# A change to a kernel

A Trainium2 kernel in raw Bass. Each change is traced through the code before it is run; then its result is given, and at the end why.

## The inputs

From the reference program:

~~~python
D_MODEL = 1024
BATCH = 1
SEQ = 256
DEPTH = 1
DEC_BATCH = 1
DEC_SEQ = 2048
PAST_LEN = 256
GRID_W = 64
GLA_HEADS = 4
GLA_DK = 64
GLA_DV = 128
GLA_LOWRANK = 16
GLA_GATE_NORM = 16.0
GLA_CHUNK = 64
ATT_HEADS = 8
ATT_KV_HEADS = 2
HEAD_DIM = 64
ROPE_AXIS_DIM = HEAD_DIM // 2
ROPE_THETA = 10000.0
Q_BLOCK = 128
D_FF = -(-8 * D_MODEL // (3 * 256)) * 256
N_MOD = 6
EPS = 1e-6
SPLIT_SIZES = (GLA_HEADS * GLA_DK, GLA_HEADS * GLA_DK, GLA_HEADS * GLA_DV, GLA_HEADS * GLA_DV,
               2 * GLA_LOWRANK, ATT_HEADS * HEAD_DIM, ATT_KV_HEADS * HEAD_DIM, ATT_KV_HEADS * HEAD_DIM)
D_IN_PROJ = sum(SPLIT_SIZES)
D_MIX = GLA_HEADS * GLA_DV + ATT_HEADS * HEAD_DIM
kernel_name = 'hybrid_gla_gqa_prefix_dit_step'
F32 = jnp.float32
_drawn_inputs = setup_inputs
def setup_inputs(seed: int = 0) -> dict:
    key = jax.random.key(seed)
    ks = jax.random.split(key, 24)
    nrm = jax.random.normal
    D = D_MODEL
    return {
        'x_prompt': nrm(ks[0], (BATCH, SEQ, D), F32),
        'x_sample': nrm(ks[1], (DEC_BATCH, DEC_SEQ, D), F32),
        'cache_k': nrm(ks[2], (DEC_BATCH, DEPTH, PAST_LEN, ATT_KV_HEADS, HEAD_DIM), F32),
        'cache_v': nrm(ks[3], (DEC_BATCH, DEPTH, PAST_LEN, ATT_KV_HEADS, HEAD_DIM), F32),
        'state_gla_fwd': nrm(ks[4], (DEC_BATCH, DEPTH, GLA_HEADS, GLA_DK, GLA_DV), F32),
        'state_gla_bwd': nrm(ks[5], (DEC_BATCH, DEPTH, GLA_HEADS, GLA_DK, GLA_DV), F32),
        'c': nrm(ks[6], (DEC_BATCH, D), F32),
        'c_ctx': nrm(ks[7], (D,), F32),
        'ada_w': nrm(ks[8], (DEPTH, D, N_MOD * D), F32) * D ** -0.5,
        'ada_b': nrm(ks[9], (DEPTH, N_MOD * D), F32) * 0.02,
        'norm1_g': 1.0 + 0.02 * nrm(ks[10], (DEPTH, D), F32),
        'norm2_g': 1.0 + 0.02 * nrm(ks[11], (DEPTH, D), F32),
        'w_in': nrm(ks[12], (DEPTH, D, D_IN_PROJ), F32) * D ** -0.5,
        'w_gk2': nrm(ks[13], (DEPTH, 2, GLA_LOWRANK, GLA_HEADS * GLA_DK), F32) * GLA_LOWRANK ** -0.5,
        'b_gk2': nrm(ks[14], (DEPTH, 2, GLA_HEADS * GLA_DK), F32) * 0.1,
        'gla_norm_g': 1.0 + 0.02 * nrm(ks[15], (DEPTH, GLA_DV), F32),
        'q_norm_g': 1.0 + 0.02 * nrm(ks[16], (DEPTH, HEAD_DIM), F32),
        'k_norm_g': 1.0 + 0.02 * nrm(ks[17], (DEPTH, HEAD_DIM), F32),
        'w_out': nrm(ks[18], (DEPTH, D_MIX, D), F32) * D_MIX ** -0.5,
        'w_ffn1': nrm(ks[19], (DEPTH, D, D_FF), F32) * D ** -0.5,
        'w_ffn3': nrm(ks[20], (DEPTH, D, D_FF), F32) * D ** -0.5,
        'w_ffn2': nrm(ks[21], (DEPTH, D_FF, D), F32) * D_FF ** -0.5,
        'final_g': 1.0 + 0.02 * nrm(ks[22], (D,), F32),
    }
def setup_inputs(seed=0):
    import zlib
    import numpy as np
    out = dict(_drawn_inputs(seed))
    spreads = {}
    factors = {'cache_k': 8.0,
     'cache_v': 8.0,
     'state_gla_fwd': 42.384,
     'state_gla_bwd': 41.289,
     'norm1_g': 3.301,
     'norm2_g': 12.319,
     'gla_norm_g': 7.974,
     'q_norm_g': 8.0,
     'k_norm_g': 8.142,
     'final_g': 7.956}
    for name, (base, spread) in spreads.items():
        noise = np.random.default_rng([zlib.crc32(name.encode()), seed]).standard_normal(out[name].shape)
        drawn = base * np.exp(spread * noise) if base else spread * noise
        out[name] = __import__('jax').numpy.asarray(drawn.astype(out[name].dtype))
    for name, factor in factors.items():
        out[name] = (out[name] * factor).astype(out[name].dtype)
    return out
~~~

## The kernel

This version passes the check below. Parts that the changes do not touch are left out, as marked.

~~~python
from contextlib import ExitStack
import numpy as np
import concourse.bass as bass
from concourse import mybir
F32 = mybir.dt.float32
F32R = mybir.dt.float32r
U32 = mybir.dt.uint32
ALU = mybir.AluOpType
ACT = mybir.ActivationFunctionType
AX = mybir.AxisListType
P = 128
D_MODEL = 1024
KC = D_MODEL // P
T_LAT = 2048
T_CTX = 256
PAST = 256
N_LAT = T_LAT // P
N_CTX = T_CTX // P
NT = N_LAT + N_CTX
GH = 4
DK = 64
DV = 128
LR = 16
AH = 8
KVH = 2
HD = 64
D_GLA = 2 * GH * DK + 2 * GH * DV + 2 * LR
D_ATT = AH * HD + 2 * KVH * HD
D_FF = 2816
NF = D_FF // P
EPS = 1e-6
CH = 64
# ... lines 33 to 37 left out
def wait(eng, sem, value):
    if not (isinstance(value, int) and value <= 0):
        eng.wait_ge(sem, value)
class Step:
    def __init__(self, half, par, static):
        self.half, self.par, self.static = half, par, static
# ... lines 44 to 53 left out
        for par in range(2):
# ... lines 55 to 59 left out
def bc(ap, axis, n):
    a = ap.unsqueeze(axis)
    shape = list(a.shape)
    shape[axis] = n
    return a.to_broadcast(shape)
class Names:
    pass
class Phase:
    def __init__(self, nc, stack, name):
        self.nc, self.stack, self.name = nc, stack, name
        self.s = Names()
        self.handles = []
        stack.callback(self.clear)
    def semaphores(self, names):
        new = [self.nc.alloc_semaphore(name=f"{self.name}_{n}") for n in names.split()]
        self.handles += new
        return new
# ... lines 77 to 79 left out
    def sb(self, name, shape, dt=F32):
        return self.stack.enter_context(self.nc.sbuf_tensor(f"{self.name}_{name}", shape, dt))
    def ps(self, name, cols=512):
        return self.stack.enter_context(self.nc.psum_tensor(f"{self.name}_{name}", [P, cols], F32))
def modulation(nc, g):
    NCH = N_MOD * D_MODEL // 512
    with ExitStack() as stack:
        ph = Phase(nc, stack, "mod")
        s = ph.s
        (s.rows, s.w0, s.w1, s.silu, s.tr, s.cT, s.acc, s.bias, s.out, s.back, s.mtr, s.mT, s.done) = ph.semaphores(
            "rows w0 w1 silu tr cT acc bias out back mtr mT done")
# ... lines 91 to 104 left out
        with nc.Block() as block:
# ... lines 106 to 148 left out
            def _(dve):
# ... lines 150 to 153 left out
                with dve.Fori(0, NCH // 2) as i:
                    for par in range(2):
                        dve.wait_ge(s.acc, i * 2 + (par + 1))
                        cols = bass.ds(i * 1024 + par * 512, 512)
# ... lines 158 to 168 left out
class Front:
    def __init__(self, ph, s, g, norm, used):
        self.s, self.g, self.norm, self.used = s, g, norm, used
        (s.x0, s.x1, s.sq, s.ms, s.rstd, s.xn, s.tr, s.hT, s.hi, s.split) = ph.semaphores("x0 x1 sq ms rstd xn tr hT hi split")
# ... lines 173 to 178 left out
        self.hi = ph.sb("hi", [P, 2, KC, P], F32R)
        self.lo = ph.sb("lo", [P, 2, KC, P], F32R)
        self.p_tr = ph.ps("p_tr", 1024)
    def load(self, sp, T):
        t, half, par = T
        wait(sp, self.s.tr, t - 1)
        src = self.g.x_tile(t)
        sp.dma_start(self.x[:, par, :], src).then_inc([self.s.x0, self.s.x1][par], 16)
    def squares(self, act, T):
        t, half, par = T
# ... lines 189 to 192 left out
        t, half, par = T
# ... lines 194 to 198 left out
        t, half, par = T
        pool.wait_ge(self.s.ms, t + 1)
        pool.tensor_tensor(self.rstd[:, par, :], self.ms[:, par, :], self.g.neg_half[:, 0:1], ALU.pow).then_inc(self.s.rstd, 1)
    def transpose(self, pe, T):
        t, half, par = T
        pe.wait_ge(self.s.xn, t + 1)
        wait(pe, self.s.hT, t)
        for k in range(KC):
            last = pe.transpose(self.p_tr[:, k * P:(k + 1) * P], self.x[:, par, k * P:(k + 1) * P], self.g.ident[:, :])
        last.then_inc(self.s.tr, 1)
    def modulate(self, act, T):
        t, half, par = T
# ... lines 211 to 213 left out
        for k in range(KC):
            last = act.activation(self.hT[:, k, :], self.p_tr[:, k * P:(k + 1) * P], ACT.Identity,
                                  bias=self.g.lnp[:, self.norm, c, 1, k:k + 1], scale=self.g.lnp[:, self.norm, c, 0, k:k + 1])
        last.then_inc(self.s.hT, 1)
    def split(self, dve, T):
        t, half, par = T
# ... lines 220 to 224 left out
def load_split_weights(ph, s, w_dram, n_k, cols, w_hi, w_lo, stage):
    (s.w0, s.w1, s.w_hi, s.w_lo) = ph.semaphores("w0 w1 w_hi w_lo")
    def sp_part(sp):
        for k in range(n_k):
            wait(sp, s.w_lo, k - 1)
            sp.dma_start(stage[:, k % 2, 0:cols], w_dram[k * P:(k + 1) * P, :]).then_inc([s.w0, s.w1][k % 2], 16)
    def act_part(act):
        for k in range(n_k):
            act.wait_ge([s.w0, s.w1][k % 2], 16 * (k // 2 + 1))
            act.activation(w_hi[:, k, :], stage[:, k % 2, 0:cols], ACT.Copy).then_inc(s.w_hi, 1)
    def dve_part(dve):
        for k in range(n_k):
            dve.wait_ge(s.w_hi, k + 1)
            dve.tensor_tensor(w_lo[:, k, :], stage[:, k % 2, 0:cols], w_hi[:, k, :].bitcast(F32), ALU.subtract).then_inc(s.w_lo, 1)
    return sp_part, act_part, dve_part
def split_product(pe, out, parts, first, last):
    (ah, al), (bh, bl) = parts
# ... lines 242 to 247 stand in the diff
        ph = Phase(nc, stack, "qkv")
        s = ph.s
        (s.gain, s.gmul, s.rope0, s.rope1, s.mq, s.mkv, s.eq, s.ekv, s.psq, s.ssh, s.msh, s.rsh, s.cs, s.qn, s.m1, s.m2,
         s.rot, s.hq, s.lo_q, s.hk, s.lo_k, s.vhi, s.vlo, s.ptr, s.eptr, s.eptk, s.qout0, s.qout1, s.cache) = ph.semaphores(
            "gain gmul rope0 rope1 mq mkv eq ekv psq ssh msh rsh cs qn m1 m2 rot hq lo_q hk lo_k vhi vlo ptr eptr eptk qout0 qout1 cache")
        fr = Front(ph, s, g, 0, s.mkv)
        w_hi = ph.sb("w_hi", [P, KC, D_ATT], F32R)
# ... lines 255 to 257 left out
        gain = ph.sb("gain", [P, 2, NH, HD])
# ... lines 259 to 268 left out
        rot = ph.sb("rot", [P, 2, NH, HD])
        qhl = ph.sb("qhl", [P, AH, 2, HD], F32R)
        khl = ph.sb("khl", [P, KVH, 4, HD], F32R)
        qT = ph.sb("qT", [P, 2, AH, P], F32R)
        p_q = [ph.ps("p_q0"), ph.ps("p_q1")]
        p_kv = ph.ps("p_kv")
        p_t = ph.ps("p_t", 1536)
# ... lines 276 to 279 left out
        with nc.Block() as block:
            @block.sync
            def _(sp):
                q_g, k_g = g.q_norm_g, g.k_norm_g
                half = HD // 4
                with nc.allow_non_contiguous_dma(reason="gains"):
                    for n, gg in enumerate((q_g, k_g)):
                        sp.dma_start(gsrc[:, 2 * n, :], gg.to_broadcast([P, HD])).then_inc(s.gain, 16)
                        for a in range(2):
                            for h in range(2):
                                src = gg[:, (2 * a + 1 - h) * half:(2 * a + 2 - h) * half].to_broadcast([P, half])
# ... lines 291 to 312 left out
            def _(act):
                w_act(act)
                def step(U):
# ... lines 316 to 330 left out
                    if T := U.at(4):
                        t, hf, par = T
                        act.wait_ge(s.ptr, t + 1)
                        if isinstance(t, int) and t < 2:
                            pass
                        else:
                            act.wait_ge([s.qout0, s.qout1][par], hf * 16)
                        act.activation(qT[:, par], p_t[:, 0:AH * P].rearrange("p (h q) -> p h q", h=AH), ACT.Copy).then_inc(s.eptr, 1)
                        kt = key_tile(t)
                        col = kt * P
                        act.activation(g.keysT[:, :, :, bass.ds(col, P)],
                                       p_t[:, AH * P:(AH + 4) * P].rearrange("p (g a q) -> p g a q", g=KVH, a=2), ACT.Copy).then_inc(s.eptk, 1)
                steps(act, 4, step)
# ... lines 344 to 349 stand in the diff
                    last = dve.tensor_copy(gain[:, n, AH:NH, :], bc(gsrc[:, 2 + n, :], 1, KVH))
                last.then_inc(s.gmul, 1)
                w_dve(dve)
                def step(U):
                    if T := U.at(0):
                        fr.normalise(dve, T)
                    if T := U.at(1):
                        fr.split(dve, T)
                    if T := U.at(3):
# ... lines 359 to 364 left out
                        src = qkv[:, par, NH * HD:D_ATT].rearrange("p (g d) -> p g d", g=KVH)
# ... lines 366 to 372 left out
                        dve.tensor_tensor(v_here[:, :, HD:2 * HD], src, v_here[:, :, 0:HD].bitcast(F32), ALU.subtract).then_inc(s.vlo, 1)
                        dve.wait_ge(s.qn, t + 1)
                        dve.wait_ge(s.cs, t + 1)
                        dve.tensor_tensor(m1[:, :, :], qn[:, :, :], cs[:, 0], ALU.mult).then_inc(s.m1, 1)
                        dve.wait_ge(s.m1, t + 1)
                        dve.wait_ge(s.m2, t + 1)
                        dve.tensor_tensor(rot[:, par], m1[:, :, :], m2[:, :, :], ALU.add).then_inc(s.rot, 1)
                        dve.wait_ge(s.rot, t + 1)
                        wait(dve, s.ptr, t)
                        dve.tensor_copy(qhl[:, :, 0, :], rot[:, par, 0:AH, :]).then_inc(s.hq, 1)
                        dve.tensor_copy(khl[:, :, 0:2, :], bc(rot[:, par, AH:NH, :], 2, 2)).then_inc(s.hk, 1)
# ... lines 384 to 391 stand in the diff
                pool.wait_ge(s.gmul, 1)
                def step(U):
                    if T := U.at(0):
                        fr.root(pool, T)
                    if T := U.at(3):
                        t, hf, par = T
# ... lines 398 to 400 left out
                        pool.tensor_tensor(cs[:, 0], gain[:, 0], bc(rope[:, par, 0, :], 1, NH), ALU.mult)
                        pool.tensor_tensor(cs[:, 1], gain[:, 1], bc(rope[:, par, 1, :], 1, NH), ALU.mult).then_inc(s.cs, 1)
# ... lines 403 to 413 left out
            def _(pe):
                pe.wait_ge(s.w_lo, KC)
                def step(U):
# ... lines 417 to 431 left out
                    if T := U.at(3):
# ... lines 433 to 437 left out
                        for h in range(AH):
                            pe.transpose(p_t[:, h * P:(h + 1) * P], qhl[:, h].rearrange("p a d -> p (a d)").bitcast(F32), g.ident[:, :])
                        for n in range(4):
                            last = pe.transpose(p_t[:, (AH + n) * P:(AH + n + 1) * P],
                                                khl[:, n // 2, 2 * (n % 2):2 * (n % 2) + 2, :].rearrange("p a d -> p (a d)").bitcast(F32),
                                                g.ident[:, :])
                        last.then_inc(s.ptr, 1)
                steps(pe, 4, step)
def attention(nc, g):
# ... lines 447 to 649 stand in the diff
                    dve.tensor_copy(v_here[:, :, 0:HD], cvr[:, t]).then_inc(s.ckh, 1)
                dve.wait_ge(s.ck, 32)
                for t in range(2):
                    dve.tensor_copy(ckp[:, t, :, 0:2, :], bc(ckr[:, t], 2, 2)).then_inc(s.ckh, 1)
                dve.wait_ge(s.ckh, 4)
# ... lines 655 to 699 stand in the diff
    with ExitStack() as stack:
        ph = Phase(nc, stack, "gp")
        s = ph.s
        (s.b0, s.b1, s.b2, s.b3, s.e0, s.e1, s.e2, s.e3, s.o0, s.o1) = ph.semaphores(
            "b0 b1 b2 b3 e0 e1 e2 e3 o0 o1")
        b, e, o = [s.b0, s.b1, s.b2, s.b3], [s.e0, s.e1, s.e2, s.e3], [s.o0, s.o1]
# ... lines 706 to 723 left out
                def step(U):
                    if T := U.at(3):
                        t, hf, par = T
                        for j in range(NB):
                            sp.wait_ge(e[j], t + 1)
                        sp.dma_start(g.proj_tile(t), out[:, par, :]).then_inc(o[par], 16)
                    if T := U.at(0):
                        fr.load(sp, T)
# ... lines 732 to 737 left out
                def step(U):
                    if T := U.at(0):
                        fr.squares(act, T)
                    if T := U.at(1):
                        fr.modulate(act, T)
                    if T := U.at(2):
                        evacuate(act, lambda a, c: act.activation(a, c, ACT.Copy), T, (0, 2))
# ... lines 745 to 748 left out
                def step(U):
                    if T := U.at(0):
                        fr.normalise(dve, T)
                    if T := U.at(1):
                        fr.split(dve, T)
                    if T := U.at(2):
                        evacuate(dve, dve.tensor_copy, T, (1, 3))
# ... lines 756 to 758 left out
                def step(U):
                    if T := U.at(0):
                        fr.root(pool, T)
# ... lines 762 to 781 left out
def gla_states(nc, g):
    NG = 2 * GH * DK
    with ExitStack() as stack:
        ph = Phase(nc, stack, "gs")
# ... lines 786 to 798 left out
        ab = ph.sb("ab", [P, NG])
# ... lines 800 to 805 left out
        qt = ph.sb("qt", [P, GH, 2, DK])
        kt = ph.sb("kt", [P, GH, 2, DK])
# ... lines 808 to 818 left out
        with nc.Block() as block:
# ... lines 820 to 856 left out
                def step(U):
                    if T := U.at(2):
                        t, hf, par = T
                        pool.wait_ge(s.e3, t + 1)
                        wait(pool, s.u, t)
                        pool.tensor_tensor(ke[:, :, :, :], bc(qk[:, par, GH * DK:V0].rearrange("p (h d) -> p h d", h=GH), 2, 2),
                                           e3[:, :, :, :], ALU.mult).then_inc(s.ke, 1)
                steps(pool, 4, step)
            @block.tensor
            def _(pe):
                pe.wait_ge(s.const, 16 * 6)
                def step(U):
# ... lines 869 to 892 left out
                    if T := U.at(3):
# ... lines 894 to 908 left out
                        for c in range(2):
                            rows = slice(c * CH, (c + 1) * CH)
# ... lines 911 to 1026 left out
def gla_outputs(nc, g):
    with ExitStack() as stack:
        ph = Phase(nc, stack, "go")
# ... lines 1030 to 1033 left out
        s.qk, s.vo, s.st = [s.qk0, s.qk1], [s.vo0, s.vo1], [s.st0, s.st1]
# ... lines 1035 to 1039 left out
        ab = ph.sb("ab", [P, 2, GH, P])
# ... lines 1041 to 1044 left out
        rs = ph.sb("rs", [P, GH])
# ... lines 1046 to 1052 left out
        p_o = [ph.ps("p_o0"), ph.ps("p_o1")]
        p_m = ph.ps("p_m")
        V0 = 2 * GH * DK
        with nc.Block() as block:
            @block.sync
            def _(sp):
# ... lines 1059 to 1061 left out
                def step(U):
# ... lines 1063 to 1066 left out
                    if T := U.at(0):
                        t, hf, par = T
                        wait(sp, s.o, t - 1)
                        src = g.qkT_tile(t).rearrange("p (h a c q) -> p h a c q", h=GH, a=2, c=2)
# ... lines 1071 to 1081 left out
                def step(U):
                    if T := U.at(1):
                        t, hf, par = T
                        pool.wait_ge(s.sg, t + 1)
                        wait(pool, s.mix, t)
                        pool.tensor_tensor(gg[:, :, :], sg[:, :, :], bc(gg_[:, :], 1, GH), ALU.mult).then_inc(s.gg, 1)
                        pool.wait_ge(s.ms, t + 1)
                        pool.tensor_tensor(rs[:, :], ms[:, :], g.neg_half[:, 0:GH], ALU.pow).then_inc(s.rs, 1)
                steps(pool, 3, step)
            @block.tensor
            def _(pe):
                def step(U):
                    if T := U.at(1):
# ... lines 1095 to 1097 left out
                        for r, (bank, done, free) in enumerate(((p_f, s.af, s.mf), (p_b, s.abk, s.mb))):
                            wait(pe, free, t)
                            rows = slice(r * DK, (r + 1) * DK)
# ... lines 1101 to 1171 left out
        ph = Phase(nc, stack, "op")
# ... lines 1173 to 1194 left out
        p_t = ph.ps("p_t", 1024)
# ... lines 1196 to 1202 left out
                def step(U):
                    if T := U.at(0):
                        t, hf, par = T
                        wait(sp, s.mlo, t - 1)
                        sp.dma_start(m[:, par].rearrange("p k q -> p (k q)"), g.mix_tile(t)).then_inc(s.m[par], 16)
                        wait(sp, s.r, t - 1)
                        sp.dma_start(x[:, par, :], g.x_tile(t)).then_inc(s.x[par], 16)
                    if T := U.at(3):
                        t, hf, par = T
                        sp.wait_ge(s.r, t + 1)
                        sp.dma_start(g.x1_tile(t), x1[:, par, :]).then_inc(s.xs[par], 16)
# ... lines 1214 to 1218 left out
                def step(U):
                    if T := U.at(2):
                        t, hf, par = T
                        pool.wait_ge(s.ms, t + 1)
                        pool.tensor_tensor(rstd[:, :], ms[:, :], g.neg_half[:, 0:1], ALU.pow).then_inc(s.rstd, 1)
                    if T := U.at(4):
                        t, hf, par = T
                        pool.wait_ge(s.hT, t + 1)
                        pool.dma_start(g.h2_tile(t), hT[:, par]).then_inc(s.hs[par], 16)
# ... lines 1228 to 1305 left out
def feed_forward(nc, g):
    BT = 512
    BTT = BT // P
    HN = 512
    KG = 4
    DOWN = [(n, k, min(k + KG, NF)) for n in range(2) for k in range(0, NF, KG)]
    ITEMS = NF + len(DOWN)
    N_LB = T_LAT // BT
    with ExitStack() as stack:
        ph = Phase(nc, stack, "ff")
# ... lines 1316 to 1335 left out
        rs = ph.sb("rs", [P, BTT])
        bank = [ph.ps(f"p{j}") for j in range(8)]
# ... lines 1338 to 1387 left out
                def body(b):
                    nt = width(b) // P
                    wait(pool, s.out, b * (16 * BTT))
                    pool.dma_start(x1[:, 0:nt, :], g.x1_rows(b, width(b))).then_inc(s.x, 16)
                    pool.dma_start(gate[:, :], g.gate2(b)).then_inc(s.x, 16)
                    for t in range(nt):
                        pool.wait_ge(s.ms, b * BTT + (t + 1))
                        pool.tensor_tensor(rs[:, t:t + 1], ms[:, t:t + 1], g.neg_half[:, 0:1], ALU.pow).then_inc(s.rs, 1)
                    for t in range(nt):
                        pool.wait_ge(s.fin, b * BTT + (t + 1))
                        pool.dma_start(g.y_rows(b, t), x1[:, t, :]).then_inc(s.out, 16)
# ... lines 1399 to 1543 left out
def hybrid_block(nc, a, outs, consts):
    with ExitStack() as top:
# ... lines 1546 to 1569 left out
        g.qT_tile, g.mix_tile, g.qkT_tile = tile_of(qT_d), tile_of(mix_d), tile_of(qkT_d)
# ... lines 1571 to 1583 left out
        g.ident = top.enter_context(nc.sbuf_tensor("ident", [P, P], F32))
        g.lnp = top.enter_context(nc.sbuf_tensor("lnp", [P, 2, 2, 2, KC], F32))
# ... lines 1586 to 1588 left out
            g.keysT = att.enter_context(nc.sbuf_tensor("keysT", [P, KVH, 2, (N_LAT + 4) * P], F32R))
            g.vals = att.enter_context(nc.sbuf_tensor("vals", [P, (N_LAT + 4) * KVH, 2 * HD], F32R))
# ... lines 1591 to 1610 left out
    inv = (np.float32(10000.0) ** (-np.arange(0, 2 * half, 2, dtype=np.float32) / np.float32(2 * half))).astype(np.float32)
# ... lines 1612 to 1641 left out
~~~

## The check

Each version is built for the chip and then run in the instruction-level simulator with its race detector on. The run must end, and the outputs must be finite and agree with the reference within bounds. A version can fail by a data race, a semaphore race, a deadlock, NaN or inf, wrong values, a read of memory that it has not written, or a refusal by the build. The simulator fills memory that was never written with NaN and refuses most reads of bytes that still belong to an earlier tile.

## Change 1, to the kernel above

~~~diff
--- before.py
+++ after.py
@@ -242,6 +242,9 @@
     pe.matmul(out, ah, bh, start=first, stop=False)
     pe.matmul(out, ah, bl, start=False, stop=False)
     return pe.matmul(out, al, bh, start=False, stop=last)
+def constant_parts(dve, parts):
+    dve.memset(parts[:, :, 3, 1:HD].bitcast(F32), 0.0)
+    dve.memset(parts[:, :, 3, 0:1].bitcast(F32), -1.0)
 def attention_projection(nc, g):
     NH = AH + KVH
     with ExitStack() as stack:
@@ -344,6 +347,7 @@
                 act.wait_ge(s.eptk, NT)
             @block.vector
             def _(dve):
+                constant_parts(dve, khl)
                 dve.wait_ge(s.gain, 16 * 10)
                 for n in range(2):
                     dve.tensor_scalar(gain[:, n, 0:AH, :], bc(gsrc[:, n, :], 1, AH), HD ** -0.5, None, ALU.mult)
@@ -384,8 +388,7 @@
                         dve.wait_ge(s.hq, t + 1)
                         dve.tensor_tensor(qhl[:, :, 1, :], rot[:, par, 0:AH, :], qhl[:, :, 0, :].bitcast(F32), ALU.subtract).then_inc(s.lo_q, 1)
                         dve.wait_ge(s.hk, t + 1)
-                        dve.tensor_tensor(khl[:, :, 2:4, :], bc(rot[:, par, AH:NH, :], 2, 2), khl[:, :, 0:2, :].bitcast(F32),
-                                          ALU.subtract).then_inc(s.lo_k, 1)
+                        dve.tensor_tensor(khl[:, :, 2, :], rot[:, par, AH:NH, :], khl[:, :, 0, :].bitcast(F32), ALU.subtract).then_inc(s.lo_k, 1)
                 steps(dve, 4, step)
             @block.gpsimd
             def _(pool):
@@ -447,203 +450,266 @@
     G4 = AH // KVH
     NKT = (T_LAT + PAST) // P
     NKC = T_CTX // P
-    ITEMS = NKT + 1
-    LAG = 2
+    NS = NKT // 2
+    ROW = 4 * P
+    FULL = T_LAT // ROW
+    N_PIECES = G4 * FULL + G4 // 2
+    PLAN = [0, 2, 2, 3, 3, 3, 3, 2, 0]
+    L_UNITS = 2 * N_LAT
+    U_UNITS = 2 * NT
     with ExitStack() as stack:
         ph = Phase(nc, stack, "att")
         s = ph.s
-        (s.ck, s.cv, s.ckh, s.ckl, s.ctr, s.cte, s.q0, s.q1, s.sc, s.mx, s.nm, s.ex, s.inv, s.lb, s.tT, s.thi, s.tlo,
-         s.pv, s.osb, s.osum, s.oo, s.st0, s.st1) = ph.semaphores(
-            "ck cv ckh ckl ctr cte q0 q1 sc mx nm ex inv lb tT thi tlo pv osb osum oo st0 st1")
+        (s.zero, s.ck, s.cv, s.ckh, s.ckl, s.ctr, s.cte, s.q0, s.q1, s.piece, s.mx, s.nm, s.turn, s.aux, s.st, s.ex, s.hi, s.lo,
+         s.pv, s.acc, s.ls, s.inv, s.osb, s.osum, s.oo, s.out0, s.out1) = ph.semaphores(
+            "zero ck cv ckh ckl ctr cte q0 q1 piece mx nm turn aux st ex hi lo pv acc ls inv osb osum oo out0 out1")
+        s.q, s.out = [s.q0, s.q1], [s.out0, s.out1]
         ckr = ph.sb("ckr", [P, 2, KVH, HD])
         cvr = ph.sb("cvr", [P, 2, KVH, HD])
         ckp = ph.sb("ckp", [P, 2, KVH, 4, HD], F32R)
-        qT = ph.sb("qT", [P, 2, G4, P], F32R)
-        prob = ph.sb("prob", [P, 2, G4, NKT * P])
-        mx = ph.sb("mx", [P, 4])
-        nm = ph.sb("nm", [P, 2])
-        rs = ph.sb("rs", [P, 2, G4])
-        inv = ph.sb("inv", [P, G4])
-        lb = ph.sb("lb", [P, G4, HD])
-        thi = ph.sb("thi", [P, 4, G4 * P], F32R)
-        tlo = ph.sb("tlo", [P, 4, G4 * P], F32R)
-        osb = ph.sb("osb", [HD, G4 * P])
+        qa = ph.sb("qa", [P, 2, ROW], F32R)
+        qb = ph.sb("qb", [P, 2, ROW], F32R)
+        mx = ph.sb("mx", [P, 2, G4, FULL + 1])
+        wm = ph.sb("wm", [P, 2, G4, P], F32R)
+        prob = ph.sb("prob", [P, 3, 2 * ROW])
+        thi = ph.sb("thi", [P, 3, 2 * ROW], F32R)
+        tlo = ph.sb("tlo", [P, 3, 2 * ROW], F32R)
+        acc = ph.sb("acc", [P, 2, ROW])
+        ones = ph.sb("ones", [P, P])
+        inv = ph.sb("inv", [P, 2, P])
+        osb = ph.sb("osb", [HD, ROW])
         osum = ph.sb("osum", [P, 2, P])
         oo = ph.sb("oo", [P, 2, 2 * P])
-        p_s = ph.ps("p_s", 2560)
-        p_t = [ph.ps("p_t0"), ph.ps("p_t1")]
-        p_o = ph.ps("p_o")
-        PIECES = [(0, 1024), (1024, 2048), (2048, 2304)]
+        p_s = [ph.ps("p_s0", 2 * ROW), ph.ps("p_s1", 2 * ROW)]
+        p_r = [ph.ps("p_r0"), ph.ps("p_r1")]
+        p_o = [ph.ps("p_o0"), ph.ps("p_o1")]
         def unit(n, qt, kv):
             u = Names()
             u.n, u.qt, u.kv = n, qt, kv
-            if isinstance(n, int) and n >= 2 * N_LAT:
-                u.nkt, u.kt0 = NKC, NKT
-                u.items0 = 2 * N_LAT * ITEMS + (n - 2 * N_LAT) * (NKC + 1)
-                u.pieces = [(0, T_CTX)]
-                u.piece0 = 2 * N_LAT * G4 * 3 + (n - 2 * N_LAT) * G4
-                u.tile0 = 2 * N_LAT * NKT + (n - 2 * N_LAT) * NKC
-                u.slot0 = u.tile0
+            if isinstance(n, int) and n >= L_UNITS:
+                m = n - L_UNITS
+                u.nds, u.kt0, u.pieces = NKC // 2, NKT, G4 // 2
+                u.g0, u.p0, u.a0 = L_UNITS * NS + m, L_UNITS * N_PIECES + m * u.pieces, L_UNITS * (2 * NS - 1) + m
+                u.step_no = [L_UNITS * NS + m]
             else:
-                u.nkt, u.kt0 = NKT, 0
-                u.items0 = n * ITEMS
-                u.pieces = PIECES
-                u.piece0 = n * (G4 * 3)
-                u.tile0 = n * NKT
+                u.nds, u.kt0, u.pieces = NS, 0, N_PIECES
+                u.g0, u.p0, u.a0 = n * NS, n * N_PIECES, n * (2 * NS - 1)
+                u.step_no = [kv * NS + j for j in range(NS)]
             return u
-        def units(eng, body):
-            before = None
-            for kv in range(KVH):
-                u = unit(kv, 0, kv)
-                body(u, before)
-                before = u
-            with eng.Fori(1, N_LAT) as qt:
-                before = unit(qt * 2 - 1, qt - 1, 1)
-                for kv in range(KVH):
-                    u = unit(qt * 2 + kv, qt, kv)
-                    body(u, before)
-                    before = u
-            before = unit(2 * N_LAT - 1, N_LAT - 1, 1)
-            for qt in range(N_LAT, NT):
-                for kv in range(KVH):
-                    u = unit(2 * qt + kv, qt, kv)
-                    body(u, before)
-                    before = u
-            body(None, before)
-        def share(b, h):
-            if b is None:
-                return []
-            n = b.nkt + 1
-            cut = [n * x // G4 for x in range(G4 + 1)]
-            return list(range(cut[h], cut[h + 1]))
-        def bank(b, j):
-            if isinstance(b.n, int) and b.n >= 2 * N_LAT:
-                return (b.items0 + j) % 2
-            return (b.kv * ITEMS + j) % 2
-        def slot(b, j):
-            if isinstance(b.n, int) and b.n >= 2 * N_LAT:
-                return (b.tile0 + j) % 4
-            return (b.kv * NKT + j) % 4
+        def of(n):
+            return unit(n, n // 2, n % 2)
+        class Walk:
+            def __init__(self, e=None):
+                self.index, self.fin, self.out, self.done, self.ring = 1, None, None, [None, None], [None, None]
+                if e is not None:
+                    b = unit(e.n - 1, e.qt - 1, 1)
+                    self.index, self.done = 0, [(b, NS - 2), (b, NS - 1)]
+                    self.ring = [(s.mx, e.p0 + N_PIECES), (s.aux, e.n + 1)]
+            def item(self, sem, count):
+                bank, before = self.index % 2, self.ring[0]
+                self.index += 1
+                self.ring = [self.ring[1], (sem, count)]
+                return p_r[bank], before
+            def pieces(self, v, i0, n):
+                return [(v, i, self.item(s.mx, v.p0 + (i + 1))) for i in range(i0, i0 + n)]
+            def step(self, e, j, v, i0, n, turn):
+                S = Names()
+                S.now = (e, j) if e is not None else None
+                S.low, S.val, S.fin, S.out = self.done[1], self.done[0], None, self.out
+                S.early = self.pieces(v, i0, n) if n and (e is None or e.nds == 1) else []
+                S.turn = (v, self.item(s.aux, v.n + 1)) if turn else None
+                if self.fin is not None:
+                    S.fin = (self.fin, self.item(s.inv, self.fin.n + 1))
+                S.max = self.pieces(v, i0, n) if n and not S.early else []
+                self.out = self.fin
+                self.fin = S.val[0] if S.val is not None and S.val[1] == S.val[0].nds - 1 else None
+                self.done = [self.done[1], S.now]
+                return S
+            def unit_steps(self, e, v):
+                i0 = 0
+                for j in range(e.nds):
+                    n = 0
+                    if v is not None:
+                        n = min(PLAN[j], v.pieces - i0) if e.nds > 1 else v.pieces
+                    yield self.step(e, j, v, i0, n, v is not None and j == e.nds - 1)
+                    i0 += n
+        def schedule(eng, step):
+            w = Walk()
+            step(w.step(None, 0, of(0), 0, N_PIECES, True))
+            for n in range(2):
+                for S in w.unit_steps(of(n), of(n + 1)):
+                    step(S)
+            with eng.Fori(1, N_LAT - 1) as qt:
+                e = unit(qt * 2, qt, 0)
+                w = Walk(e)
+                m = unit(qt * 2 + 1, qt, 1)
+                for S in w.unit_steps(e, m):
+                    step(S)
+                for S in w.unit_steps(m, unit(qt * 2 + 2, qt + 1, 0)):
+                    step(S)
+            w = Walk(of(L_UNITS - 2))
+            for n in range(L_UNITS - 2, U_UNITS):
+                for S in w.unit_steps(of(n), of(n + 1) if n + 1 < U_UNITS else None):
+                    step(S)
+            for _ in range(4):
+                step(w.step(None, 0, None, 0, 0, False))
         with nc.Block() as block:
             @block.sync
             def _(sp):
                 for t in range(2):
                     sp.dma_start(ckr[:, t].rearrange("p g d -> p (g d)"), g.cache_k[t * P:(t + 1) * P, :]).then_inc(s.ck, 16)
                     sp.dma_start(cvr[:, t].rearrange("p g d -> p (g d)"), g.cache_v[t * P:(t + 1) * P, :]).then_inc(s.cv, 16)
-                def body(u, b):
-                    if u is not None:
-                        wait(sp, s.sc, u.piece0 - len(u.pieces) * G4)
-                        sp.dma_start(qT[:, u.kv].rearrange("p h q -> p (h q)").bitcast(F32), g.qT_tile(u.qt)[:, u.kv * G4 * P:(u.kv + 1) * G4 * P]
-                                     ).then_inc([s.q0, s.q1][u.kv], 16)
-                units(sp, body)
+                def load(v):
+                    src = g.qT_tile(v.qt)[:, v.kv * ROW:(v.kv + 1) * ROW]
+                    sp.dma_start(qa[:, v.kv, :].bitcast(F32), src).then_inc(s.q[v.kv], 16)
+                    sp.dma_start(qb[0:HD, v.kv, :].bitcast(F32), src[0:HD, :]).then_inc(s.q[v.kv], 16)
+                def step(S):
+                    if S.now is None:
+                        if S.turn:
+                            load(S.turn[0])
+                        return
+                    e, j = S.now
+                    if j == 0 and not (isinstance(e.n, int) and e.n == U_UNITS - 1):
+                        wait(sp, s.st, e.g0)
+                        n = e.n + 1
+                        load(unit(n, e.qt + e.kv, 1 - e.kv))
+                schedule(sp, step)
             @block.gpsimd
             def _(pool):
-                def body(u, b):
-                    if b is not None:
+                def step(S):
+                    if S.now:
+                        e, j = S.now
+                        sl = e.step_no[j] % 3
+                        before = e.a0 + 2 * j - 1
+                        pool.wait_ge(s.ex, e.g0 + (j + 1))
+                        a, b = prob[:, sl, 0:ROW], prob[:, sl, ROW:2 * ROW]
+                        if j == 0:
+                            wait(pool, s.ls, e.n - 1)
+                            pool.tensor_tensor(acc[:, e.kv, :], a, b, ALU.add).then_inc(s.acc, 1)
+                        else:
+                            pool.wait_ge(s.acc, before)
+                            pool.tensor_tensor(acc[:, e.kv, :], acc[:, e.kv, :], a, ALU.add).then_inc(s.acc, 1)
+                            pool.wait_ge(s.acc, before + 1)
+                            pool.tensor_tensor(acc[:, e.kv, :], acc[:, e.kv, :], b, ALU.add).then_inc(s.acc, 1)
+                    if S.out:
+                        b = S.out
                         pool.wait_ge(s.oo, b.n + 1)
-                        pool.dma_start(g.mix_tile(b.qt)[:, (4 + 2 * b.kv) * P:(6 + 2 * b.kv) * P], oo[:, b.kv, :]
-                                       ).then_inc([s.st0, s.st1][b.kv], 16)
-                units(pool, body)
-                pool.wait_ge(s.st0, 16 * NT)
-                pool.wait_ge(s.st1, 16 * NT)
+                        pool.dma_start(g.mix_tile(b.qt)[:, (4 + 2 * b.kv) * P:(6 + 2 * b.kv) * P], oo[:, b.kv, :]).then_inc(s.out[b.kv], 16)
+                schedule(pool, step)
+                for kv in range(KVH):
+                    pool.wait_ge(s.out[kv], 16 * NT)
             @block.tensor
             def _(pe):
                 pe.wait_ge(s.ckl, 1)
                 for t in range(2):
                     for n in range(4):
-                        last = pe.transpose(p_s[:, (t * 4 + n) * P:(t * 4 + n + 1) * P],
+                        last = pe.transpose(p_s[0][:, (t * 4 + n) * P:(t * 4 + n + 1) * P],
                                             ckp[:, t, n // 2, 2 * (n % 2):2 * (n % 2) + 2, :].rearrange("p a d -> p (a d)").bitcast(F32),
                                             g.ident[:, :])
                 last.then_inc(s.ctr, 1)
                 pe.wait_ge(s.cte, 2)
-                def values(b, j):
-                    pe.wait_ge(s.tlo, b.tile0 + (j + 1))
-                    if j == 0:
-                        wait(pe, s.osum, b.n)
-                    sl = slot(b, j)
-                    v = g.vals[:, (b.kt0 + j) * KVH + b.kv, :]
-                    pe.matmul(p_o[:, :], v, thi[:, sl, :], start=j == 0, stop=False)
-                    pe.matmul(p_o[:, :], v, tlo[:, sl, :], start=False, stop=j == b.nkt - 1).then_inc(s.pv, 1)
-                def ring(b, j):
-                    if j < b.nkt:
+                def piece(v, i, item):
+                    bank, before = item
+                    if i == 0:
+                        pe.wait_ge(s.q[v.kv], v.qt * 32 + 32)
+                    if before:
+                        pe.wait_ge(*before)
+                    if v.nds > 1 and i < G4 * FULL:
+                        h, c = i // FULL, i % FULL
+                        pe.matmul(bank[:, :], qa[:, v.kv, h * P:(h + 1) * P], g.keysT[:, v.kv, 0, c * ROW:(c + 1) * ROW],
+                                  start=True, stop=True).then_inc(s.piece, 1)
+                    else:
+                        h0 = 2 * (i - G4 * FULL if v.nds > 1 else i)
+                        k0 = (v.kt0 + 2 * (v.nds - 1)) * P
+                        for n in range(2):
+                            last = pe.matmul(bank[:, n * 2 * P:(n + 1) * 2 * P], qa[:, v.kv, (h0 + n) * P:(h0 + n + 1) * P],
+                                             g.keysT[:, v.kv, 0, k0:k0 + 2 * P], start=True, stop=True)
+                        last.then_inc(s.piece, 1)
+                def step(S):
+                    for v, i, item in S.early:
+                        piece(v, i, item)
+                    if S.turn:
+                        v, (bank, before) = S.turn
+                        pe.wait_ge(s.nm, v.n + 1)
+                        pe.wait_ge(*before)
+                        for h in range(G4):
+                            last = pe.transpose(bank[:, h * P:(h + 1) * P], wm[:, v.kv, h, :].bitcast(F32), g.ident[:, :])
+                        last.then_inc(s.turn, 1)
+                    if S.now:
+                        e, j = S.now
                         if j == 0:
-                            pe.wait_ge(s.ex, b.n * G4 + G4)
-                        if j >= 2:
-                            pe.wait_ge(s.tlo, b.tile0 + (j - 1))
-                        elif j == 1:
-                            wait(pe, s.oo, b.n)
-                        else:
-                            wait(pe, s.tlo, b.tile0)
-                        for h in range(G4):
-                            last = pe.transpose(p_t[bank(b, j)][:, h * P:(h + 1) * P], prob[:, b.kv, h, j * P:(j + 1) * P], g.ident[:, :])
-                        last.then_inc(s.tT, 1)
-                    else:
-                        pe.wait_ge(s.lb, b.n + 1)
-                        pe.wait_ge(s.tlo, b.tile0 + (j - 1))
-                        for n in range(2):
-                            last = pe.transpose(p_t[bank(b, j)][:, n * P:(n + 1) * P],
-                                                lb[:, 2 * n:2 * n + 2, :].rearrange("p h d -> p (h d)"), g.ident[:, :])
-                        last.then_inc(s.tT, 1)
-                    if j >= LAG:
-                        values(b, j - LAG)
-                    if j == b.nkt:
-                        for jj in range(b.nkt - LAG + 1, b.nkt):
-                            values(b, jj)
-                def body(u, b):
-                    for h in range(G4):
-                        if u is not None:
-                            if h == 0:
-                                pe.wait_ge([s.q0, s.q1][u.kv], u.qt * 16 + 16)
-                            wait(pe, s.ex, u.n * G4 + h)
-                            for i, (c0, c1) in enumerate(u.pieces):
-                                for c in range(c0, c1, 512):
-                                    e = min(c + 512, c1)
-                                    q = qT[:, u.kv, h]
-                                    for ab in range(2):
-                                        last = pe.matmul(p_s[:, c:e], q, g.keysT[:, u.kv, ab, u.kt0 * P + c:u.kt0 * P + e],
-                                                         start=ab == 0, stop=ab == 1)
-                                last.then_inc(s.sc, 1)
-                        for j in share(b, h):
-                            ring(b, j)
-                units(pe, body)
+                            pe.wait_ge(s.aux, e.n + 1)
+                            pe.wait_ge(s.q[e.kv], e.qt * 32 + 32)
+                        wait(pe, s.ex, e.g0 + (j - 1))
+                        bank = p_s[e.step_no[j] % 2]
+                        for i in range(2):
+                            kt = slice((e.kt0 + 2 * j + i) * P, (e.kt0 + 2 * j + i + 1) * P)
+                            pe.matmul(bank[:, i * ROW:(i + 1) * ROW], g.keysT[:, e.kv, 0, kt], qa[:, e.kv, :], start=True, stop=False)
+                            last = pe.matmul(bank[:, i * ROW:(i + 1) * ROW], g.keysT[:, e.kv, 1, kt], qb[:, e.kv, :], start=False, stop=True)
+                        last.then_inc(s.st, 1)
+                    if S.fin:
+                        b, (bank, before) = S.fin
+                        pe.wait_ge(s.acc, b.a0 + (2 * b.nds - 1))
+                        pe.wait_ge(*before)
+                        pe.matmul(bank[:, :], ones[:, :], acc[:, b.kv, :], start=True, stop=True).then_inc(s.ls, 1)
+                    pieces = list(S.max)
+                    if S.val:
+                        b, j = S.val
+                        pe.wait_ge(s.lo, b.g0 + (j + 1))
+                        if j == 0:
+                            wait(pe, s.osum, b.n - 1)
+                        sl = b.step_no[j] % 3
+                        for i in range(2):
+                            v = g.vals[:, (b.kt0 + 2 * j + i) * KVH + b.kv, :]
+                            cols = slice(i * ROW, (i + 1) * ROW)
+                            pe.matmul(p_o[b.kv][:, :], v, thi[:, sl, cols], start=j == 0 and i == 0, stop=False)
+                            last = pe.matmul(p_o[b.kv][:, :], v, tlo[:, sl, cols], start=False, stop=j == b.nds - 1 and i == 1)
+                            if i == 1:
+                                last.then_inc(s.pv, 1)
+                            if pieces:
+                                piece(*pieces.pop(0))
+                    for p in pieces:
+                        piece(*p)
+                schedule(pe, step)
             @block.scalar
             def _(act):
                 act.wait_ge(s.ctr, 1)
                 for t in range(2):
                     act.activation(g.keysT[:, :, :, (N_LAT + t) * P:(N_LAT + t + 1) * P],
-                                   p_s[:, t * 512:(t + 1) * 512].rearrange("p (g a q) -> p g a q", g=KVH, a=2), ACT.Copy).then_inc(s.cte, 1)
-                def high(b, j):
-                    if j == b.nkt:
-                        return
-                    act.wait_ge(s.tT, b.items0 + (j + 1))
-                    wait(act, s.pv, b.tile0 + (j - 3))
-                    act.activation(thi[:, slot(b, j), :], p_t[bank(b, j)][:, :], ACT.Copy).then_inc(s.thi, 1)
-                def body(u, b):
-                    for h in range(G4):
-                        js = share(b, h)
-                        for j in js[:2]:
-                            high(b, j)
-                        if u is not None:
-                            act.wait_ge(s.nm, u.n * G4 + (h + 1))
-                            if h == 0:
-                                if isinstance(u.n, int):
-                                    pb = unit(u.n - 1, 0, 1 - u.kv).items0 if u.n >= 2 else 0
-                                    wait(act, s.tT, pb)
-                                else:
-                                    act.wait_ge(s.tT, (u.n - 1) * ITEMS)
-                                wait(act, s.inv, u.n - 1)
-                            w = u.nkt * P
-                            act.activation(prob[:, u.kv, h, 0:w], p_s[:, 0:w], ACT.Exp, bias=nm[:, h % 2:h % 2 + 1],
-                                           accum_out=rs[:, u.kv, h:h + 1]).then_inc(s.ex, 1)
-                        for j in js[2:]:
-                            high(b, j)
-                    if b is not None:
-                        act.wait_ge(s.pv, b.tile0 + b.nkt)
+                                   p_s[0][:, t * 512:(t + 1) * 512].rearrange("p (g a q) -> p g a q", g=KVH, a=2), ACT.Copy).then_inc(s.cte, 1)
+                def step(S):
+                    if S.turn:
+                        v, (bank, _) = S.turn
+                        act.wait_ge(s.turn, v.n + 1)
+                        wait(act, s.st, v.g0 - (NS if v.nds > 1 else 1))
+                        act.activation(qb[HD:P, v.kv, :], bank[HD:P, :], ACT.Copy).then_inc(s.aux, 1)
+                    if S.now:
+                        e, j = S.now
+                        sl = e.step_no[j] % 3
+                        act.wait_ge(s.st, e.g0 + (j + 1))
+                        wait(act, s.lo, e.g0 + (j - 2))
+                        if j >= 3:
+                            act.wait_ge(s.acc, e.a0 + (2 * (j - 3) + 1))
+                        elif e.nds > 1:
+                            wait(act, s.acc, e.a0 + 2 * (j - 3))
+                        else:
+                            act.wait_ge(s.acc, e.a0)
+                        act.activation(prob[:, sl, :], p_s[e.step_no[j] % 2][:, :], ACT.Exp).then_inc(s.ex, 1)
+                        act.wait_ge(s.ex, e.g0 + (j + 1))
+                        wait(act, s.pv, e.g0 + (j - 2))
+                        act.activation(thi[:, sl, :], prob[:, sl, :], ACT.Copy).then_inc(s.hi, 1)
+                    if S.fin:
+                        b = S.fin[0]
+                        act.wait_ge(s.pv, b.g0 + b.nds)
                         wait(act, s.osum, b.n)
-                        act.activation(osb[:, :], p_o[HD:P, :], ACT.Copy).then_inc(s.osb, 1)
-                units(act, body)
+                        act.activation(osb[:, :], p_o[b.kv][HD:P, :], ACT.Copy).then_inc(s.osb, 1)
+                schedule(act, step)
             @block.vector
             def _(dve):
+                dve.memset(ones[:, :], 1.0)
+                dve.memset(wm[:, :, :, :].bitcast(F32), 0.0).then_inc(s.zero, 1)
+                for t in range(2):
+                    constant_parts(dve, ckp[:, t])
                 dve.wait_ge(s.cv, 32)
                 for t in range(2):
                     v_here = g.vals[:, (N_LAT + t) * KVH:(N_LAT + t + 1) * KVH, :]
@@ -655,45 +721,60 @@
                 for t in range(2):
                     v_here = g.vals[:, (N_LAT + t) * KVH:(N_LAT + t + 1) * KVH, :]
                     dve.tensor_tensor(v_here[:, :, HD:2 * HD], cvr[:, t], v_here[:, :, 0:HD].bitcast(F32), ALU.subtract)
-                    last = dve.tensor_tensor(ckp[:, t, :, 2:4, :], bc(ckr[:, t], 2, 2), ckp[:, t, :, 0:2, :].bitcast(F32), ALU.subtract)
+                    last = dve.tensor_tensor(ckp[:, t, :, 2, :], ckr[:, t], ckp[:, t, :, 0, :].bitcast(F32), ALU.subtract)
                 last.then_inc(s.ckl, 1)
-                def low(b, j):
-                    if j == b.nkt:
-                        return
-                    dve.wait_ge(s.thi, b.tile0 + (j + 1))
-                    sl = slot(b, j)
-                    dve.tensor_tensor(tlo[:, sl, :], p_t[bank(b, j)][:, :], thi[:, sl, :].bitcast(F32), ALU.subtract).then_inc(s.tlo, 1)
-                def body(u, b):
-                    for h in range(G4):
-                        if u is not None:
-                            for i, (c0, c1) in enumerate(u.pieces):
-                                dve.wait_ge(s.sc, u.piece0 + (h * len(u.pieces) + i + 1))
-                                last = dve.tensor_reduce(mx[:, i:i + 1], p_s[:, c0:c1], AX.X, ALU.max)
-                            last.then_inc(s.mx, 1)
-                            dve.wait_ge(s.mx, u.n * G4 + (h + 1))
-                            wait(dve, s.ex, u.n * G4 + (h - 1))
-                            dve.tensor_reduce(nm[:, h % 2:h % 2 + 1], mx[:, 0:len(u.pieces)], AX.X, ALU.max, negate=True).then_inc(s.nm, 1)
-                        if b is not None and h == 0:
-                            dve.wait_ge(s.ex, b.n * G4 + G4)
-                            dve.reciprocal(inv[:, :], rs[:, b.kv, :]).then_inc(s.inv, 1)
-                            dve.wait_ge(s.inv, b.n + 1)
-                            dve.tensor_copy(lb[:, :, :], bc(inv[:, :], 2, HD)).then_inc(s.lb, 1)
-                        for j in share(b, h):
-                            low(b, j)
-                    if b is not None:
+                dve.wait_ge(s.zero, 1)
+                def piece(v, i, item):
+                    bank = item[0]
+                    if i == 0:
+                        wait(dve, s.nm, v.n - 1)
+                    dve.wait_ge(s.piece, v.p0 + (i + 1))
+                    if v.nds > 1 and i < G4 * FULL:
+                        h, c = i // FULL, i % FULL
+                        dve.tensor_reduce(mx[:, v.kv, h, c:c + 1], bank[:, :], AX.X, ALU.max).then_inc(s.mx, 1)
+                    else:
+                        h0 = 2 * (i - G4 * FULL if v.nds > 1 else i)
+                        dve.tensor_reduce(mx[:, v.kv, h0:h0 + 2, FULL], bank[:, :].rearrange("p (h k) -> p h k", h=2), AX.X, ALU.max).then_inc(s.mx, 1)
+                    if i == v.pieces - 1:
+                        dve.wait_ge(s.mx, v.p0 + v.pieces)
+                        wait(dve, s.turn, v.n - 1)
+                        parts = mx[:, v.kv, :, :] if v.nds > 1 else mx[:, v.kv, :, FULL:FULL + 1]
+                        dve.tensor_reduce(wm[:, v.kv, :, HD], parts, AX.X, ALU.max).then_inc(s.nm, 1)
+                def step(S):
+                    for p in S.early:
+                        piece(*p)
+                    if S.low:
+                        b, j = S.low
+                        sl = b.step_no[j] % 3
+                        dve.wait_ge(s.hi, b.g0 + (j + 1))
+                        dve.tensor_tensor(tlo[:, sl, :], prob[:, sl, :], thi[:, sl, :].bitcast(F32), ALU.subtract).then_inc(s.lo, 1)
+                    if S.out:
+                        b = S.out
                         dve.wait_ge(s.osb, b.n + 1)
-                        ov = p_o[0:HD, :].rearrange("p (n e q) -> p n e q", e=2, q=P)
+                        wait(dve, s.oo, b.n)
+                        ov = p_o[b.kv][0:HD, :].rearrange("p (n e q) -> p n e q", e=2, q=P)
                         sv = osb[:, :].rearrange("p (n e q) -> p n e q", e=2, q=P)
                         for e in range(2):
                             last = dve.tensor_tensor(osum[e * HD:(e + 1) * HD, :, :], ov[:, :, e, :], sv[:, :, e, :], ALU.add)
                         last.then_inc(s.osum, 1)
                         dve.wait_ge(s.osum, b.n + 1)
-                        dve.wait_ge(s.tT, b.items0 + (b.nkt + 1))
+                        dve.wait_ge(s.inv, b.n + 1)
                         if not (isinstance(b.qt, int) and b.qt == 0):
-                            dve.wait_ge([s.st0, s.st1][b.kv], b.qt * 16)
+                            dve.wait_ge(s.out[b.kv], b.qt * 16)
                         dve.tensor_tensor(oo[:, b.kv, :], osum[:, :, :].rearrange("p n q -> p (n q)"),
-                                          p_t[bank(b, b.nkt)][:, 0:2 * P], ALU.mult).then_inc(s.oo, 1)
-                units(dve, body)
+                                          inv[:, :, :].rearrange("p n q -> p (n q)"), ALU.mult).then_inc(s.oo, 1)
+                    if S.fin:
+                        b, (bank, _) = S.fin
+                        dve.wait_ge(s.ls, b.n + 1)
+                        wait(dve, s.oo, b.n)
+                        lv = bank[:, :].rearrange("p (n e q) -> p n e q", e=2, q=P)
+                        for e in range(2):
+                            rows = slice(e * HD, (e + 1) * HD)
+                            last = dve.reciprocal(inv[rows, :, :], lv[rows, :, e, :])
+                        last.then_inc(s.inv, 1)
+                    for p in S.max:
+                        piece(*p)
+                schedule(dve, step)
 def gla_projection(nc, g):
     NB = 4
     BW = D_GLA // NB
~~~

### Trace

1. Hunks in order.
 - `constant_parts` is new: DVE memsets into slot 3 of a parts tensor, 0 in columns 1:64 and -1 in column 0.
 - Projection: it is called on `khl`, and the low part now fills slot 2 only.
 - Attention constants and buffers: `NS`, `PLAN`, `prob`/`thi`/`tlo` with 3 slots, `acc`, `wm`, `qa`, `qb`; PSUM `p_s` x2, `p_r` x2, `p_o` x2; 27 semaphores.
 - `unit`, `Walk` and `schedule` replace `units`, `share`, `bank` and `slot`.
 - All five engine bodies are rewritten. Pool now sums probabilities, and PE computes transposed scores.
 - Cache setup: `ckp` slot 3 is constant, slot 2 is low.

2. Do the constants carry the right mathematics? Each key transpose with a=1 takes slots 2 and 3, so `keysT[...,1,...]` has the low keys in rows 0:64, -1 in row 64 and 0 below. `qb` rows 0:64 are the high query. Rows 64:128 come from the transpose of `wm`, whose column 64 holds the maximum and whose other columns are zero. The sum is hi*hi + hi*lo + lo*hi - max; only lo*lo is dropped. The shift is common to numerator and denominator. Values hold. The memsets on `khl` come before `lo_k` on the same queue, and every slot has a writer.

3. Space. `prob` shrinks from 2*4*2304*4 = 73728 bytes to 12288, while `thi` and `tlo` each go from 8192 to 12288. PSUM is 2*2+2+2 = 8 banks, exactly the 8 that the Trainium skill's PSUM page gives. Each matmul writes at most 512 columns. Pool's adds touch only SBUF: `prob`, `acc`. The two fp32 operands `ones` and `acc` match in dtype. `wm[:, v.kv, :, HD]` is [128,4], as is the reduction of [128,4,5] or [128,4,1].

4. Piece counts: FULL = 4, N_PIECES = 18, and PLAN sums to 18. Full pieces cover keys 0:2048 and the pair pieces 2048:2304. Context pieces start at 18*128. These agree with the key ranges used by the score steps.

5. Does the `p_r` parity survive entering the Fori? The prologue has 19 items from index 1, giving 20. Unit 0 has 19, giving 39, and unit 1 has 20, giving 59, which is odd, but `Walk(e)` restarts at 0. So unit 2's first piece uses bank 0, last used by turn index 58, while its listed wait is on `s.mx`. PE has already executed `pe.wait_ge(s.aux, e.n + 1)` at j = 0, which covers Activation's read of that turn. The next item uses bank 1, last read by DVE for index 57; the turn needed `s.nm`, which followed that `s.mx`. The mismatch is ordered. An iteration has 40 items, so parity is stable after that, and the tail also starts at 0.

6. Query loads. Unit n at j = 0 waits `s.st >= e.g0`, so units up to n-1 have finished with `qa[1-kv]` before n+1 is loaded. The two DMAs add 32 and PE waits `v.qt * 32 + 32`, the full count. For context unit 32, `v.g0 - 1` = 287, met after unit 31's j = 7. No cycle appears there.

7. Other ring waits, with g = g0+j. `p_s` waits `ex >= g-1`, which covers step g-2. `thi` waits `pv >= g-2`, which covers step g-3. `tlo` is written after `hi`, which inherits that. `prob` against the DVE reader waits `lo >= g-2`, which is right. `p_o` waits `osum >= n-1`, covering unit n-2. `osb`, `inv` and `osum` wait counts that cover the previous unit, and `acc` waits `ls >= n-1`. All close.

8. `prob` has a second reader, Pool. Does Activation wait for it? Pool increments `s.acc` once at j = 0 and twice at each later j, so after step j the count is a0+2j+1, and a latent unit has 17. `a0 = n * 17` agrees. For j >= 3 the wait is `e.a0 + (2 * (j - 3) + 1)`, exactly the count after step j-3.

9. For j < 3 the slot's earlier user is step k = 6+j of the previous unit. Pool finishes it at (a0-17)+2(6+j)+1 = a0+2j-4. The code has `wait(act, s.acc, e.a0 + 2 * (j - 3))`, which is a0+2j-6. Unit 1 has a0 = 17, giving this table:
 - j = 0, slot 9%3 = 0, previous user unit 0 step 6: needed 13, waited 11.
 - j = 1, slot 1, previous user step 7: needed 15, waited 13.
 - j = 2, slot 2, previous user step 8: needed 17, waited 15.
 The count 11 is reached after step 5, so both Pool adds of step 6, on `prob[:, 0, 0:ROW]` and `prob[:, 0, ROW:2 * ROW]`, may be pending when `act.activation(prob[:, sl, :], ...)` overwrites the slot.

10. Could another wait supply the order at unit 1, j = 0? Activation waits on `st` 10, `lo` 7 and, at the preceding step, `turn`.
 - PE's `st` depends on `ex`, `aux` and `q`, which pass through Pool only by Activation's own earlier `s.acc` waits, at most 11.
 - `lo` depends on `hi`, which depends on `pv`; these too involve Pool only by Activation's earlier `s.acc` waits.
 - PE reads `s.acc` only in `S.fin`. For unit 0 that is at unit 1 j = 2, after the score matmuls of that step, so Activation's j = 2 exp need not follow it.
 - `S.out` on Pool comes at j = 3.
 - Activation's own last `s.acc` wait, at unit 0 j = 8, was 11, again step 5.
 Nothing orders Pool's step 6 reads before the overwrite. A middle unit such as n = 10 has a0 = 170: it waits 164 and needs 166. The same gap repeats at each latent unit boundary.

11. Context units wait `e.a0`, which is the full preceding total: for unit 32, 32*17 = 544. They are ordered. For unit 0 the counts are non-positive and no earlier user exists, so the first affected point is unit 1.

12. Weighing. No deadlock, unwritten read or plain operand violation was found. The one open matter is the unordered write against Pool reads of `prob` at the first three steps of each latent unit after the first. It is a missing ordering edge whatever the timing, so a race detector should flag it before any output is compared. Wrong sums in `acc` would be the later symptom if timing is unlucky. The forecast is a data race on `prob` between Activation and Pool.

Verdict before the run: it fails with a data race (chance of passing: 8 in 100).

### Result

The version failed with a data race.

~~~text
RaceCondition: Single-core race (core 0)
WRITE(att_prob) without proper synchronization with prior op READ(att_prob) which is Pool instruction #125, but this WRITE is only synchronized with Pool instructions through #124.
Prior Instruction I-2156 :  PL TensorTensor wait:S[att_acc]>=11 out=[dt.float32@att_acc_set:[[1024, 128], [1, 512]]] in=[dt.float32@att_acc_set:[[1024, 128], [1, 512]], dt.float32@att_prob_set:[[3072, 128], [1, 512]]] op=AluOpType.add  update:S[att_acc]++1
Current Instruction I-3745 : ACT Activation wait:S[att_acc]>=11 out=[dt.float32@att_prob_set:[[3072, 128], [1, 1024]]] in=[dt.float32@att_p_s1_set:[[1024, 128], [1, 1024]], 0, 1, 0] func=ActivationFunctionType.Exp  update:S[att_ex]++1
~~~

## Trying a fix

Step 9 found this: the Exp write of `att_prob` and the unfinished Pool add both show `S[att_acc]>=11`. Those are unit 1, j = 0 and unit 0, step 6. The wait must reach 13, generally `e.a0 + 2 * (j - 2)`; other printed acc counts agree.

~~~diff
--- before.py
+++ after.py
@@ -692,5 +692,5 @@
                             act.wait_ge(s.acc, e.a0 + (2 * (j - 3) + 1))
                         elif e.nds > 1:
-                            wait(act, s.acc, e.a0 + 2 * (j - 3))
+                            wait(act, s.acc, e.a0 + 2 * (j - 2))
                         else:
                             act.wait_ge(s.acc, e.a0)
~~~

Unit 1 now waits 13, 15 and 17, the counts after both adds of steps 6, 7 and 8; unit 0 gets -4, -2 and 0, which `wait` skips. Pool reaches these counts without a later exp, so no cycle appears, and no space changes. The remaining risk is a second fault hidden behind the race, perhaps in the one-step context units or in left-out lines, but the recounted ring waits close. A pass is likely. Chance of passing: 86 in 100.

The patched version passed the check.

The run confirms that the corrected wait removes the reported race and that no other fault shows in the simulator; it does not prove each of the three boundary steps alone, and the patched version was not run on a chip. The patch cures the fault. It asks for exactly the last reader's count, so it gives up only the overlap that was unsafe, and the printed code shows no second place to mend.

## Why change 1 failed

The rule, seen in the message and in the code's counts, is that a write that reuses a slot must be ordered after the last read by every reader, for instance by a wait that covers that reader's increment, another chain of waits, an explicit drain or a barrier; here there was none of these. Before the change Pool did not read `prob`: PE's transposes did, and Activation's wait on `s.tT` covered them. A chip is exposed too: the Trainium skill's architecture overview calls unsynchronised concurrent access to the same memory a real hazard. Wrong sums would depend on timing.

The trace in hindsight. The forecast was right. Step 9 decided it, and step 10 rightly excluded other orderings.

Step 5 is false in "unit 2's first piece uses bank 0": the pieces issued during unit 2's steps belong to unit 3, and the first comes at j = 1, since `PLAN` starts with 0. Its bank argument still stands, because PE's `s.aux` wait comes at j = 0.

The patched version changes only this wait and passed, so the simulator found no fault in the `p_r` handover, the query loads or the other rings. By the code's counts the gaps at j = 1 and j = 2 were real too; the message names only one pair.

To carry over. When a ring of slots runs across units and one consumer increments unevenly (once at the first step, twice afterwards), compute the count after the slot's last reader at each unit boundary and compare it with the producer's wait, separately for each consumer. Where the wait is short, the reuse is safe only if something else, such as another chain of waits, an explicit drain or a barrier, puts it after that read.
